# Two-layer trunk of SSD and attention mixers, memory attention and gated FFNs

A Trainium2 kernel in raw Bass, and a series of changes to it. Each change is traced through the code, then its result is given.

The kernel streams all projection and FFN weights as numbered units through a ring of four slots: SP loads `raw[u % RING]` once `unit_used` shows that unit u - 4 is finished, ScalarE rounds it to `hi`, and VectorE forms `lo` as the remainder. TensorE multiplies each unit in three products of high and low parts and accumulates in `acc`, two blocks in alternation. Between units the four compute engines walk the same `PLAN`, whose steps do the transposes, convolution, scan, attention and norms, those outside `NO_BANK` in four PSUM banks. Each bank use is ordered by `bank_full` and `bank_read` counts, and the results listed in `NAT` are copied by ScalarE into two `nat` buffers taken in turn by `NAT_ORDER`. Explicit semaphores order work across engines and, outside TensorE, dependent instructions on one engine.

## The inputs

The reference program's inputs, by name, type and shape:

~~~text
x: float32 [1, 256, 1024]
mem: float32 [1, 256, 1024]
mix_norm_g: float32 [2, 1024]
ffn_norm_g: float32 [2, 1024]
mem_norm_g: float32 [1024]
mem_w_kv: float32 [2, 1024, 1024]
mem_q_norm_g: float32 [2, 128]
mem_k_norm_g: float32 [2, 128]
ssd_w_in: float32 [1, 1024, 4632]
ssd_conv_w: float32 [1, 4, 2560]
ssd_conv_b: float32 [1, 2560]
ssd_dt_bias: float32 [1, 24]
ssd_a_log: float32 [1, 24]
ssd_d: float32 [1, 24]
ssd_norm_g: float32 [1, 1536]
ssd_w_out: float32 [1, 2048, 1024]
sb_w_in: float32 [1, 1024, 5120]
sb_q_norm_g: float32 [1, 128]
sb_k_norm_g: float32 [1, 128]
sb_w_out: float32 [1, 2048, 1024]
ffn_w_gate_up: float32 [2, 1024, 5632]
ffn_w_down: float32 [2, 2816, 1024]
~~~

## The kernel

This version passes the check below. Parts that the changes do not touch are left out, as marked.

~~~python
from contextlib import ExitStack
import concourse.bass as bass
from concourse import mybir
P = 128
SEQ, D, MEM = 256, 1024, 256
TOK = SEQ // P
KT = D // P
MIX = 2 * D
MEM_W = MIX // 4
MEM_HEADS = 4
INNER = MIX - MEM_W
GROUPS, STATE, HP = 4, 128, 64
HEADS = INNER // HP
HPG = HEADS // GROUPS
GW = INNER // GROUPS
CONV = 4
CONV_DIM = INNER + 2 * GROUPS * STATE
SB_HEADS = INNER // P
FFN = ((-(-8 * D // 3) + 255) // 256) * 256
EPS = 1e-6
FT = CONV_DIM // P
MT = MIX // P
HT = FFN // P
SCALE = float(P) ** -0.5
RING = 4
COLS = 512
UNIT_KT = 4
QM0 = INNER + CONV_DIM
DTQ = (HEADS + MEM_W) // 2
XB = INNER
IN0 = [("dtq0", QM0, DTQ), ("dtq1", QM0 + DTQ, DTQ),
       ("B", XB + INNER, COLS), ("C", XB + INNER + COLS, COLS),
       ("xs0", XB, COLS), ("xs1", XB + COLS, COLS), ("xs2", XB + 2 * COLS, COLS),
       ("km0", 0, COLS), ("vm0", MEM_W, COLS), ("km1", 0, COLS), ("vm1", MEM_W, COLS),
       ("z0", 0, COLS), ("z1", COLS, COLS), ("z2", 2 * COLS, COLS)]
IN1 = [("qm1", 3 * INNER, COLS)] + [(f"k{j}", INNER + j * COLS, COLS) for j in range(3)] + \
      [b for j in range(3) for b in ((f"q{j}", j * COLS, COLS), (f"v{j}", 2 * INNER + j * COLS, COLS))]
FFN_BLOCKS = FFN // 256
OUT0_ROWS = [12, 0, 14, 2, 4, 6, 8, 10]
OUT1_ROWS = [12, 14, 0, 2, 4, 6, 8, 10]
DOWN_ROWS = list(range(0, HT, 2))
U_IN0 = 0
U_OUT0 = U_IN0 + 2 * len(IN0)
U_FFN0 = U_OUT0 + len(OUT0_ROWS)
U_DOWN0 = U_FFN0 + 2 * FFN_BLOCKS
# ... lines 46 to 49 left out
UNITS = U_DOWN1 + len(DOWN_ROWS)
U_SEG = 17
# ... lines 52 to 59 left out
GC = [(g, c) for g in range(GROUPS) for c in range(TOK)]
HEAD_NORMS = ["qm0", "km0", "km1", "qm1", "k0", "k1", "k2", "q0", "q1", "q2"]
PLAN = {u: [] for u in range(-1, UNITS)}
def _plan():
    def at(u, *steps):
        PLAN[u] += steps
    def block_end(name):
        names = [n for n, _, _ in IN0]
        if name in names:
            return U_IN0 + 2 * names.index(name) + 1
        return U_IN1 + 2 * [n for n, _, _ in IN1].index(name) + 1
    def input_transposes(u, p):
        at(u, *[("xT", p, t, h) for t in range(TOK) for h in range(2)])
    at(-1, ("par", 0))
    input_transposes(-1, 0)
    at(1, ("par", 1))
    at(2, ("dt",))
    at(5, ("cs",))
    at(6, ("memnorm",))
    at(8, ("csT",))
    at(5, ("hT", "qm0", 0), ("hT", "qm0", 1))
    for i, u in enumerate((6, 8, 10, 12, 14)):
        for h in range(2):
            at(u + h, ("xb", i, h))
            if i >= 3:
                continue
            at(u + h + 1, ("silu", i, h))
        if i == 0:
            at(7, ("memT", 0, 0), ("memT", 0, 1))
        elif i == 1:
            at(9, ("memT", 1, 0), ("memT", 1, 1))
        elif i == 2:
            at(11, ("Bn",))
        elif i == 3:
            at(12, ("G", 0), ("G", 1))
        if i >= 3:
            at(u + 1, ("xsn", i - 3, 0), ("xsn", i - 3, 1), ("silu", i, 0))
            if i == 3:
                at(u + 2, ("silu", i, 1))
# ... lines 99 to 108 left out
    def memory_attention(l, u_scores, u_p, u_o):
        for u, (hp, t) in zip(u_scores, [(0, 0), (0, 1), (1, 0), (1, 1)]):
            at(u, ("sc", l, hp, t))
            at(u + 1, ("pn", l, hp, t))
        for hp in range(2):
            at(u_p[2 * hp], ("pT", l, 2 * hp))
            at(u_p[2 * hp + 1], ("pT", l, 2 * hp + 1))
            at(u_o[hp], ("mo", l, hp))
        for steps in PLAN.values():
            if ("mo", l, 0) in steps and ("pT", l, 2) in steps:
                assert steps.index(("mo", l, 0)) < steps.index(("pT", l, 2))
# ... lines 120 to 139 left out
            at(u + 2 * i + 1, ("O", b - 1), ("O", b))
    for n in ("qm1", "k0", "k1", "k2", "q0", "q1", "q2"):
        at(block_end(n) + 2, ("hT", n, 0), ("hT", n, 1))
    k = block_end("qm1") + 4
    memory_attention(1, (k, k + 2, k + 2, k + 4), (k + 5, k + 5, k + 8, k + 8), (k + 6, k + 12))
    for n in HEAD_NORMS:
        at(block_end("dtq1" if n == "qm0" else n) + 1, ("hn", n))
    input_transposes(U_FFN1 - 1, 3)
_plan()
NO_BANK = ("gate", "silu", "seg", "segm", "pn", "dt", "memnorm", "sps", "zd", "hn")
EARLY, MIDDLE = ("seg", "pn", "zd", "sps", "hn"), ("segm",)
USES = {s: i for i, s in enumerate(s for u in sorted(PLAN) for s in PLAN[u] if s[0] not in NO_BANK)}
NAT = {"qm0": ("hT", "qm0", 1), "B": ("xb", 0, 1), "C": ("xb", 1, 1), "xs0": ("xb", 2, 1),
       "xs1": ("xb", 3, 1), "xs2": ("xb", 4, 1), "km0": ("hT", "km0", 1), "km1": ("hT", "km1", 1)}
NAT.update({n: ("hT", n, 1) for n in ("qm1", "k0", "k1", "k2", "q0", "q1", "q2")})
NAT_ORDER = list(NAT)
assert HEAD_NORMS == [n for n in NAT_ORDER if n[0] in "kq"]
CONV_TILES = [12, 16, 0, 4, 8]
def trunk(nc, x, mem, mix_norm_g, ffn_norm_g, mem_norm_g, mem_w_kv, mem_q_norm_g, mem_k_norm_g,
          ssd_w_in, ssd_conv_w, ssd_conv_b, ssd_dt_bias, ssd_a_log, ssd_d, ssd_norm_g, ssd_w_out,
          sb_w_in, sb_q_norm_g, sb_k_norm_g, sb_w_out, ffn_w_gate_up, ffn_w_down, out):
    F, R, I32 = mybir.dt.float32, mybir.dt.float32r, mybir.dt.int32
    ACT, ALU, AX = mybir.ActivationFunctionType, mybir.AluOpType, mybir.AxisListType
    ctx = ExitStack()
    with ctx:
        def sb(name, shape, dt=F):
            return ctx.enter_context(nc.sbuf_tensor(name, shape, dt))
        def under(specs):
            guards = [nc.sbuf_tensor(*s) for s in specs]
            made = [g.__enter__() for g in guards]
            for g in reversed(guards):
                g.__exit__(None, None, None)
            return made
        UW = UNIT_KT * COLS
# ... lines 174 to 189 left out
        ROWS_A, ROWS_B = 80 + 20 + 8, 16 + 12 + 6
# ... lines 191 to 196 left out
        def cols(n):
            taken[0] += n
            return small[:, taken[0] - n:taken[0]]
# ... lines 200 to 237 left out
        def qmT(l, h):
            return qmT0[:, h:h + 2, :] if l == 0 else hg[h // 2].rearrange("p (a b) t -> p a (b t)", a=2)
        acc = [[ctx.enter_context(nc.psum_tensor(f"acc{i}{j}", [P, COLS], F)) for j in range(2)]
               for i in range(2)]
        bank = [ctx.enter_context(nc.psum_tensor(f"bank{i}", [P, COLS], F)) for i in range(4)]
        cs_rows = nc.dram_tensor("cs_rows", (TOK * GROUPS, HPG * P), F, kind="Internal").ap()
        sems = {}
        def S(name):
            if name not in sems:
                sems[name] = ctx.enter_context(nc.semaphore(name))
            return sems[name]
# ... lines 249 to 253 left out
        bank_read = [S(f"bank_read{i}") for i in range(4)]
        def col_unit(w, c0, width, half):
            rows = w[half * UNIT_KT * P:(half + 1) * UNIT_KT * P, c0:c0 + width]
            return rows.rearrange("(t p) n -> p t n", p=P)
        def gate_up_unit(l, j, half):
            return [col_unit(ffn_w_gate_up[l], g * FFN + j * 256, 256, half) for g in range(2)]
        def row_unit(w, kt):
            return w[kt * P:(kt + 2) * P, :].rearrange("(t p) n -> p t n", p=P)
        SRC = []
        for name, c0, width in IN0:
            w = mem_w_kv[int(name[2])] if name[1:2] == "m" else ssd_w_in[0]
            SRC += [(col_unit(w, c0, width, h), UNIT_KT * width) for h in range(2)]
        SRC += [(row_unit(ssd_w_out[0], kt), UW) for kt in OUT0_ROWS]
        SRC += [(gate_up_unit(0, j, h), UW) for j in range(FFN_BLOCKS) for h in range(2)]
        SRC += [(row_unit(ffn_w_down[0], kt), UW) for kt in DOWN_ROWS]
        SRC += [(col_unit(sb_w_in[0], c0, w_, h), UNIT_KT * w_) for _, c0, w_ in IN1 for h in range(2)]
        SRC += [(row_unit(sb_w_out[0], kt), UW) for kt in OUT1_ROWS]
        SRC += [(gate_up_unit(1, j, h), UW) for j in range(FFN_BLOCKS) for h in range(2)]
        SRC += [(row_unit(ffn_w_down[1], kt), UW) for kt in DOWN_ROWS]
        LANDED = []
        for u, (src, _) in enumerate(SRC):
            LANDED.append((LANDED[u - RING] if u >= RING else 0) + 16 * (2 if isinstance(src, list) else 1))
        ENDS = {}
        for i, (name, _, width) in enumerate(IN0):
            ENDS[U_IN0 + 2 * i + 1] = ("block", A_IN0 + i, name, width)
        for i, (name, _, width) in enumerate(IN1):
            ENDS[U_IN1 + 2 * i + 1] = ("block", A_IN1 + i, name, width)
        for l, (u, a) in enumerate(((U_FFN0, A_FFN0), (U_FFN1, A_FFN1))):
            for j in range(FFN_BLOCKS):
                ENDS[u + 2 * j + 1] = ("ffn", a + j, l, j)
        for i, (u, a) in enumerate(((U_FFN0, A_OUT0), (U_IN1, A_DOWN0), (U_FFN1, A_OUT1), (UNITS, A_DOWN1))):
            ENDS[u - 1] = ("rows", a, i)
        done_before, total = {}, 0
        for u in sorted(ENDS):
            kind, a = ENDS[u][:2]
            done_before[a] = total
            total += 3 if kind == "rows" else 1
        def wait_acc(eng, u, j, rows_j=None):
            kind, a = ENDS[u][:2]
            if j == (3 if kind == "rows" else 1):
                eng.wait_ge(unit_used, u + 1)
            else:
                eng.wait_ge(acc_done, done_before[a] + j + 1)
        ROWS_AT = [A_OUT0, A_DOWN0, A_OUT1, A_DOWN1]
        MODE = {}
# ... lines 299 to 303 left out
        for a in range(A_DOWN1 + 2):
            if a not in MODE:
                n_col[a % 2] += TOK
            col_free[a] = n_col[a % 2]
        def wait_acc_read(eng, a, j):
            eng.wait_ge(acc_free[a % 2], col_free[a] - TOK + j + 1)
        def T(step):
            return bank[USES[step] % 4]
        def wait_full(eng, step):
            eng.wait_ge(bank_full[USES[step] % 4], USES[step] // 4 + 1)
        def wait_read(eng, step):
            eng.wait_ge(bank_read[USES[step] % 4], USES[step] // 4 + 1)
        def filled(step, ins):
            ins.then_inc(bank_full[USES[step] % 4], 1)
        def read(step, ins):
            ins.then_inc(bank_read[USES[step] % 4], 1)
        BLOCK_ACC = {n: A_IN0 + i for i, (n, _, _) in enumerate(IN0)}
        BLOCK_ACC.update({n: A_IN1 + i for i, (n, _, _) in enumerate(IN1)})
        def natb(name):
            return nat[NAT_ORDER.index(name) % 2]
        def each(ap, n):
            return ap.unsqueeze(2).broadcast_to([P, ap.shape[1], n])
        def whole(ap, k):
            return ap.unsqueeze(1).broadcast_to([P, k, ap.shape[1]])
        def heads_of(c, g, n=HPG, first=0):
            at = c * HEADS + g * HPG + first
            return slice(at, at + n)
        def conv_w(j, ft):
            return vcol[:, j * FT + ft:j * FT + ft + 1]
        def conv_b(ft):
            return vcol[:, 80 + ft:81 + ft]
        MIX_G = ROWS_A + ROWS_B
        XT_GAIN = [MIX_G, ROWS_A, MIX_G + KT, ROWS_A + KT, 100]
        NORM_G = ROWS_A + 16
        MQ, MK, SQ_, SK_ = ROWS_A + 28, ROWS_A + 30, ROWS_A + 32, ROWS_A + 33
        def xt_index(step):
            if step[0] == "memT":
                return 4 + 2 * step[1] + step[2]
            _, p, t, h = step
            return (0 if p == 0 else 4 + 4 * p) + 2 * t + h
        def weights(h):
            c = slice(0, SEQ) if h % 2 == 0 else slice(SEQ, SEQ + P)
            return lsb[:, h // 2 % 2 * 2:h // 2 % 2 * 2 + 2, c]
        SC_ORDER = [(l, hp, t) for l in range(2) for hp in range(2) for t in range(TOK)]
        block = ctx.enter_context(nc.Block())
        @block.sync
        def _(sp):
            def x_in(t):
                for h in range(2):
                    c = slice(h * COLS, (h + 1) * COLS)
                    sp.dma_start(xr[:, t, c], x[0, t * P:(t + 1) * P, c]).then_inc(S(f"x_landed{t}{h}"), 16)
            def cs_out():
                wait_read(sp, ("csT",))
                sp.dma_start(cs_rows.rearrange("k (h t) -> (k h) t", h=HPG),
                             vrow[0:TOK * HEADS, 2, :]).then_inc(S("cs_rows_written"), 16)
            def decays_in(i):
                g, c = GC[i]
                sp.wait_ge(S("cs_rows_written"), 16)
                if i >= 3:
                    wait_full(sp, ("yd", *GC[i - 3]))
                k = c * GROUPS + g
                sp.dma_start(segs[i % 3].rearrange("p h t -> p (h t)"),
                             cs_rows[k:k + 1, :].broadcast_to([P, HPG * P])).then_inc(S(f"decays_landed{i % 3}"), 16)
            for u in range(UNITS):
# ... lines 368 to 373 left out
                if u >= RING:
                    sp.wait_ge(unit_used, u - RING + 1)
                srcs = src if isinstance(src, list) else [src]
                dst = raw[u % RING][:, 0:n].rearrange("p (t g n) -> p t g n", t=srcs[0].shape[1], g=len(srcs))
                for g, part in enumerate(srcs):
                    sp.dma_start(dst[:, :, g, :], part).then_inc(raw_landed[u % RING], 16)
                if u == 8 + RING:
                    cs_out()
# ... lines 382 to 384 left out
        def _(pool):
            nc.gpsimd.memset(ones[:], 1.0).then_inc(S("ones_made"), 1)
            pool.wait_ge(S("ones_made"), 1)
            for m, op, cm, step in ((ident, ALU.is_equal, 1, -1), (tle, ALU.is_ge, -1, 1),
                                    (tlt, ALU.is_gt, -1, 1), (tgt, ALU.is_gt, 1, -1)):
                nc.gpsimd.affine_select(out=m[:], in_=ones[:], compare_op=op, fill=0.0, base=0,
                                        pattern=[[step, P]], channel_multiplier=cm).then_inc(S("masks"), 1)
            for i, (full, rounded) in enumerate(((tgt, tgt_r), (ones, ones_r))):
                pool.wait_ge(S("masks"), 4 + i)
                nc.gpsimd.tensor_copy(rounded[:], full[:]).then_inc(S("masks"), 1)
            rows = [(0, 0, ssd_conv_w[0].rearrange("j (f p) -> (j f) p", p=P)),
# ... lines 396 to 400 left out
            for b, r, v in rows:
                pool.dma_start(vrow[r:r + v.shape[0], b, :], v).then_inc(S("vectors_landed"), 16)
            for dst, v in ((bias_b, ssd_dt_bias), (alog_b, ssd_a_log), (d_b, ssd_d)):
                pool.dma_start(dst, v.broadcast_to([P, HEADS])).then_inc(S("head_vectors_landed"), 16)
            nc.gpsimd.memset(xpad[:].rearrange("p c h n -> p (c h n)"), 0.0).then_inc(S("xpad_clear"), 1)
            pool.wait_ge(S("xpad_clear"), 1)
            def scan_inputs(g, c):
                if g == 0 and c == 0:
                    for j in range(3):
                        for t in range(TOK):
                            wait_read(pool, ("xsn", j, t))
                    pool.wait_ge(S("dtdte"), 1)
                if g:
                    wait_full(pool, ("yd", g - 1, c))
                xg = y[:, c, g * GW:(g + 1) * GW].rearrange("p (j e n) -> p j e n", e=2, n=HP)
                xp = xpad[:, c].rearrange("p (j e) n -> p j e n", e=2)
# ... lines 417 to 421 left out
                if c == 0:
                    if g:
                        wait_full(pool, ("st", g - 1))
                    nc.gpsimd.tensor_tensor(xdte[:].rearrange("p (h n) -> p h n", n=HP),
                                            y[:, 0, g * GW:(g + 1) * GW].rearrange("p (h n) -> p h n", n=HP),
                                            each(dte[:, heads_of(0, g)], HP), ALU.mult).then_inc(S("xdte"), 1)
                pool.wait_ge(S("xpad"), 2 * g + c + 1)
                pool.wait_ge(S("xdte"), g + 1)
                yg = y[:, c, g * GW:(g + 1) * GW].rearrange("p (h n) -> p h n", n=HP)
                nc.gpsimd.tensor_tensor(yg, yg, each(d_b[:, heads_of(0, g)], HP), ALU.mult).then_inc(S("skip"), 1)
            def diag_mask(v):
                return nc.gpsimd.tensor_tensor(v, v, whole(tlt[:], 2), ALU.mult)
            for u in range(-1, UNITS):
                for step in PLAN[u]:
                    kind = step[0]
                    if kind == "seg":
                        scan_inputs(step[1], step[2])
                    elif kind == "yo":
                        g = step[1]
                        wait_read(pool, ("yd", g, 1))
                        wait_read(pool, step)
                        yg = y[:, 1, g * GW:(g + 1) * GW]
                        nc.gpsimd.tensor_tensor(yg, yg, yoff[:], ALU.add).then_inc(S("y_whole"), 1)
                    elif kind == "zd":
                        wait_read(pool, ("z", step[1]))
                        diag_mask(spb[:, step[1] % 2].rearrange("p (b t) -> p b t", t=P)[:, 0:3:2, :]).then_inc(
                            S("sp_masked"), 1)
                    elif kind == "C":
                        pool.wait_ge(S("w_exp"), step[1] + 1)
                        diag_mask(weights(step[1])[:, :, 0:P]).then_inc(S("w_masked"), 1)
        @block.scalar
        def _(act):
            made = [0]
            def link(ins):
                made[0] += 1
                ins.then_inc(S("act_seq"), 1)
                act.wait_ge(S("act_seq"), made[0])
            def f(out_, in_, func=ACT.Copy, **k):
                return nc.scalar.activation(out_, in_, func, **k)
            act.dma_start(vrow[0:16, 2, :], mix_norm_g.rearrange("l (f p) -> (l f) p", p=P)).then_inc(S("gain_landed"), 16)
            act.preload_act_table_set("natural_log_exp_and_others")
            split_at = [0]
            def split_to(u):
                while split_at[0] < min(u, UNITS):
                    v = split_at[0]
                    n = SRC[v][1]
                    act.wait_ge(raw_landed[v % RING], LANDED[v])
                    f(hi[v % RING][:, 0:n], raw[v % RING][:, 0:n]).then_inc(hi_ready, 1)
                    split_at[0] += 1
            ssq_sums = [0]
            def sum_squares(p, src):
                i = ssq_sums[0]
                for t in range(TOK):
                    f(sq[:], src[:, t, :], ACT.Square, accum_out=ssq_x[:, t:t + 1]).then_inc(S("x_ssq"), 1)
                    act.wait_ge(S("x_ssq"), TOK * i + t + 1)
                ssq_sums[0] += 1
            def end_block(u, a, name, width):
                rs = rstd_x[4 if name[1:2] == "m" and name[0] in "kv" else (0 if u < U_OUT0 else 2)]
                if name == "dtq0":
                    act.wait_ge(S("rstd"), 1)
                if name == "km0":
# ... lines 483 to 485 left out
                if name in NAT_ORDER and NAT_ORDER.index(name) >= 2:
                    wait_full(act, NAT[NAT_ORDER[NAT_ORDER.index(name) - 2]])
                for t in range(TOK):
                    wait_acc(act, u, t)
# ... lines 490 to 514 left out
            def dt_scan():
                act.wait_ge(S("dt_biased"), 1)
                link(f(dta, dtv, ACT.Abs))
                link(f(dta, dta, ACT.Exp, scale=-1.0))
                f(dta, dta, ACT.Ln, bias=1.0).then_inc(S("dt_log"), 1)
                act.wait_ge(S("head_vectors_landed"), 48)
                f(alog_b, alog_b, ACT.Exp).then_inc(S("dt_log"), 1)
            def step_xT(step):
                i = xt_index(step)
                mem_ = step[0] == "memT"
                t, h = step[-2:]
                dst = (mT_hi if mem_ else aT_hi)[:, 4 * h:4 * h + 4, t * P:(t + 1) * P]
                act.wait_ge(S("hg"), i + 1)
                f(dst, hg[i % 2]).then_inc(S("aT_hi"), 1)
            def conv_first(i, h):
                step, n = ("xb", i, h), 2 * i + h
                ft = CONV_TILES[i] + 2 * h
                wait_full(act, step)
                if n >= 2:
                    act.wait_ge(S("conv_silu"), n - 1)
                for q in range(2):
                    last = f(conv[n % 2][:, q, :], T(step)[:, q * SEQ:(q + 1) * SEQ], ACT.Identity,
                             scale=conv_w(3, ft + q), bias=conv_b(ft + q))
                last.then_inc(S("conv_first"), 1)
            def conv_silu(i, h):
                wait_read(act, ("xb", i, h))
                if i >= 3 and h == 0:
                    wait_full(act, ("xsn", i - 3, 1))
                dst = bcT[:, 4 * i + 2 * h:4 * i + 2 * h + 2, :] if i < 2 else xsT[:, 2 * h:2 * h + 2, :]
                f(dst, conv[h][:], ACT.Silu).then_inc(S("conv_silu"), 1)
            def steps(step):
                kind = step[0]
                if kind in ("xT", "memT"):
# ... lines 548 to 553 left out
                elif kind == "cs":
                    wait_read(act, step)
                    f(dte, dte, ACT.Exp).then_inc(S("cs_exp"), 1)
                    f(ecs, cs[:, HEADS:2 * HEADS], ACT.Exp).then_inc(S("cs_exp"), 1)
                elif kind == "hT":
                    _, name, h = step
# ... lines 560 to 593 left out
                elif kind == "gate":
                    half = step[1]
                    if half == 0:
                        wait_acc_read(act, BLOCK_ACC["z0"], 1)
                        for t in range(TOK):
                            f(zs[:, t, 0:COLS], zs[:, t, 0:COLS], ACT.Silu).then_inc(S("z_silu"), 1)
                    for g in (2 * half, 2 * half + 1):
                        act.wait_ge(S("gated"), g + 1)
# ... lines 602 to 668 left out
            for u in range(-1, UNITS):
# ... lines 670 to 700 left out
                if u in ENDS:
# ... lines 702 to 704 left out
                    elif kind == "ffn":
# ... lines 706 to 708 left out
                        for t in range(TOK):
                            wait_acc(act, u, t)
                            f(sg[:, j % 2, t, :], acc[a % 2][t][:, 0:256], ACT.Silu,
                              scale=rstd_x[2 * l + 1][:, t:t + 1]).then_inc(S("gate_silu"), 1)
                for step in PLAN[u]:
                    if step[0] not in EARLY + MIDDLE:
# ... lines 715 to 722 left out
        def _(dve):
            made = [0]
            def link(ins):
                made[0] += 1
                ins.then_inc(S("dve_seq"), 1)
                dve.wait_ge(S("dve_seq"), made[0])
            v = nc.vector
            split_at = [0]
            def split_to(u):
                while split_at[0] < min(u, UNITS):
                    w = split_at[0]
                    n = SRC[w][1]
                    dve.wait_ge(hi_ready, w + 1)
                    v.tensor_tensor(lo[w % RING][:, 0:n], raw[w % RING][:, 0:n],
                                    hi[w % RING][:, 0:n].bitcast(F), ALU.subtract).then_inc(lo_ready, 1)
                    split_at[0] += 1
            def rsqrt(dst, ssq, n, count, done, nth):
                a, h, t = v8[:, 0:n], h8[:, 0:n], t8[:, 0:n]
                link(v.tensor_scalar(a, ssq, 1.0 / count, EPS, ALU.mult, ALU.add))
                link(v.tensor_scalar(t.bitcast(I32), a.bitcast(I32), 1, None, ALU.logical_shift_right))
                link(v.tensor_scalar(h, a, -0.5, None, ALU.mult))
                link(v.tensor_scalar(dst.bitcast(I32), t.bitcast(I32), -1.0, float(0x5f3759df), ALU.mult, ALU.add))
                for i in range(3):
                    link(v.tensor_tensor(t, dst, dst, ALU.mult))
                    link(v.tensor_tensor(t, t, h, ALU.mult))
# ... lines 748 to 752 left out
            def row_norm(p, i):
                dve.wait_ge(S("x_ssq"), TOK * i)
                rsqrt(rstd_x[p], ssq_x, 2, D, S("rstd"), i)
            def input_tile(first):
# ... lines 757 to 763 left out
                for h, step in enumerate(halves):
                    sl = (slice(None), slice(4 * h, 4 * h + 4), slice(t * P, (t + 1) * P))
                    dve.wait_ge(S("aT_hi"), xt_index(step) + 1)
                    read(step, v.tensor_tensor((mT_lo if mem_ else aT_lo)[sl], hg[h],
                                               (mT_hi if mem_ else aT_hi)[sl].bitcast(F), ALU.subtract))
            def steps(step):
                kind = step[0]
                if kind == "par" and step[1] == 0:
# ... lines 772 to 784 left out
                elif kind == "dt":
                    dve.wait_ge(S("head_vectors_landed"), 48)
                    for t in range(TOK):
                        wait_acc_read(dve, BLOCK_ACC["dtq0"], t)
                    b2 = dtv.rearrange("p (t h) -> p t h", t=TOK)
                    v.tensor_tensor(b2, b2, whole(bias_b, TOK), ALU.add).then_inc(S("dt_biased"), 1)
                    dve.wait_ge(S("dt_log"), 2)
                    link(v.scalar_tensor_tensor(dt, dtv, 0.0, dta, ALU.max, ALU.add))
# ... lines 793 to 795 left out
                elif kind == "cs":
# ... lines 797 to 799 left out
                    dve.wait_ge(S("cs_exp"), 2)
                    v.tensor_tensor(dte, dte, dt[:, 0:HEADS], ALU.mult).then_inc(S("dtdte"), 1)
                elif kind == "xb":
                    _, i, h = step
# ... lines 804 to 854 left out
                elif kind == "gate":
                    half = step[1]
                    if half == 0:
                        dve.wait_ge(S("z_silu"), TOK)
                    wait_acc_read(dve, BLOCK_ACC[("z1", "z2")[half]], 1)
                    dve.wait_ge(S("y_whole"), 2 * half + 2)
                    for g in (2 * half, 2 * half + 1):
                        s = slice(g * GW, (g + 1) * GW)
                        v.tensor_tensor(y[:, :, s], y[:, :, s], zs[:, :, s], ALU.mult).then_inc(S("gated"), 1)
                    dve.wait_ge(S("y_ssq"), TOK * 2 * (half + 1))
                    ryh = ry[:, 4 * half:4 * half + 4]
                    rsqrt(ryh, ssqy[:, 4 * half:4 * half + 4], 4, GW, S("y_rstd"), half + 1)
# ... lines 867 to 904 left out
                elif kind == "ffnT":
                    _, l, j = step
                    dve.wait_ge(S("uT_hi"), FFN_BLOCKS * l + j + 1)
                    s = slice(2 * j, 2 * j + 2)
                    read(step, v.tensor_tensor(uT_lo[:, s, :].rearrange("p k t -> p (k t)"), T(step)[:],
# ... lines 910 to 939 left out
            def head_norm(name):
                i = HEAD_NORMS.index(name)
                dve.wait_ge(S("squares"), i + 1)
                link(v.reduce_sum(ssq8, sq[:].rearrange("p (h n) -> p h n", n=P), axis=AX.X))
                rsqrt(r8, ssq8, 8, P, S("head_rstd"), i + 1)
                b = natb(name)[:].rearrange("p t (h n) -> p (t h) n", n=P)
                v.tensor_tensor(b, b, each(r8, P), ALU.mult).then_inc(S("nat_normed"), 1)
            for u in range(-1, UNITS):
                rows = u in ENDS and ENDS[u][0] == "rows"
                if u == -1 or rows:
# ... lines 950 to 954 left out
                    for t in range(TOK):
                        for h in range(2 if rows else 0):
                            wait_acc(dve, u, 2 * t + h)
                            xs_ = xr[:, t, h * COLS:(h + 1) * COLS]
                            v.tensor_tensor(xs_, acc[(ENDS[u][1] + t) % 2][h][:], xs_,
                                            ALU.add).then_inc(S("x_added"), 1)
                        if rows:
                            split_to(u + 2 + t)
# ... lines 963 to 994 left out
        def _(pe):
            mm = nc.tensor.matmul
            def begin(step):
                i = USES[step]
                if i >= 4:
                    pe.wait_ge(bank_read[i % 4], i // 4)
                return bank[i % 4]
            def tr(dst, src):
                return nc.tensor.transpose(dst, src, ident[:])
            def products(ps, stat_hi, stat_lo, mov_hi, mov_lo, first, last):
                mm(ps, stat_hi, mov_lo, start=first, stop=False)
                mm(ps, stat_hi, mov_hi, start=False, stop=False)
                return mm(ps, stat_lo, mov_hi, start=False, stop=last)
            def wait_acc_free(a, j):
                b = a - 2
                if b < 0:
                    return
                if b in MODE:
                    _, i, t = MODE[b]
                    pe.wait_ge(S("x_added"), 4 * i + 2 * t + j + 1)
                else:
                    wait_acc_read(pe, b, j)
            def col_products(u, a, half, t, width, act_hi, act_lo):
                s = u % RING
                pe.wait_ge(lo_ready, u + 1)
                if half == 0:
                    wait_acc_free(a, t)
                for k in range(UNIT_KT):
                    kt = half * UNIT_KT + k
                    tt, w = slice(t * P, (t + 1) * P), slice(k * width, (k + 1) * width)
                    last = products(acc[a % 2][t][:, 0:width], act_hi[:, kt, tt], act_lo[:, kt, tt],
                                    hi[s][:, w], lo[s][:, w], kt == 0, kt == KT - 1)
                return last
            def row_products(u, a, kt0, t, first, final, act_hi, act_lo):
                s = u % RING
                pe.wait_ge(lo_ready, u + 1)
                for h in range(2):
                    if first:
                        wait_acc_free(a + t, h)
                    for k in range(2):
                        tt, w = slice(t * P, (t + 1) * P), slice(k * D + h * COLS, k * D + (h + 1) * COLS)
                        last = products(acc[(a + t) % 2][h][:], act_hi[:, kt0 + k, tt], act_lo[:, kt0 + k, tt],
                                        hi[s][:, w], lo[s][:, w], first and k == 0, final and k == 1)
                    if final and (t, h) != (1, 1):
                        last.then_inc(acc_done, 1)
                return last
            def steps(step):
                kind = step[0]
                if kind in NO_BANK:
# ... lines 1044 to 1071 left out
                elif kind == "csT":
                    wait_read(pe, ("cs",))
                    last = nc.tensor.transpose(b[0:TOK * HEADS, 0:P], cs, ident[:])
                elif kind == "hT":
                    _, name, h = step
                    pe.wait_ge(S("nat_normed"), HEAD_NORMS.index(name) + 1)
                    for q in range(2):
                        for t in range(TOK):
# ... lines 1080 to 1131 left out
                elif kind == "sc":
                    _, l, hp, t = step
                    for h in range(2):
                        wait_read(pe, ("hT", f"km{l}", h))
                        wait_read(pe, ("hT", f"qm{l}", h))
                    for h in range(2):
                        hh = 2 * hp + h
# ... lines 1139 to 1163 left out
                elif kind == "z":
                    h = step[1]
                    for n in ("k", "q"):
                        wait_read(pe, ("hT", f"{n}{h // 4}", h % 4 // 2))
                    mm(b[:, 0:SEQ], kT[:, h, 0:P], qT[:, h, :], start=True, stop=True)
                    last = mm(b[:, SEQ:SEQ + P], kT[:, h, P:SEQ], qT[:, h, P:SEQ], start=True, stop=True)
# ... lines 1170 to 1189 left out
                    last = mm(b[:, P:SEQ], vn[:, 1, h * P:(h + 1) * P], w[:, SEQ:SEQ + P], start=False, stop=True)
                filled(step, last)
            def wait_acc_read_all(a):
                for t in range(TOK):
                    wait_acc_read(pe, a, t)
            def inputs_ready(p, t):
                for h in range(2):
                    wait_read(pe, ("memT", t, h) if p == 4 else ("xT", p, t, h))
            def column_phase(u0, a0, p, widths, memory=()):
                for i, width in enumerate(widths):
                    u, a = u0 + 2 * i, a0 + i
                    operand = (mT_hi, mT_lo) if i in memory else (aT_hi, aT_lo)
                    if i == 0:
                        inputs_ready(p, 0)
                        col_products(u, a, 0, 0, width, *operand)
                        for h in range(2):
                            steps(("xT", p, 1, h))
                        col_products(u + 1, a, 1, 0, width, *operand).then_inc(acc_done, 1)
                        inputs_ready(p, 1)
                        col_products(u, a, 0, 1, width, *operand).then_inc(unit_used, 1)
                        for step in PLAN[u]:
                            steps(step)
                        col_products(u + 1, a, 1, 1, width, *operand).then_inc(unit_used, 1)
                        for step in PLAN[u + 1]:
                            steps(step)
                        continue
                    if memory and i == min(memory):
                        for t in range(TOK):
                            inputs_ready(4, t)
                    for half in range(2):
                        last = col_products(u + half, a, half, 0, width, *operand)
                        if half == 1:
                            last.then_inc(acc_done, 1)
                        col_products(u + half, a, half, 1, width, *operand).then_inc(unit_used, 1)
                        for step in PLAN[u + half]:
                            steps(step)
            def row_phase(u0, a0, p, rows, needs, act_hi, act_lo):
                def part(i, t):
                    return row_products(u0 + i, a0, rows[i], t, i == 0, i == len(rows) - 1, act_hi, act_lo)
                n = len(rows)
                for i in range(n - 2):
                    for step in needs(rows[i]):
                        wait_read(pe, step)
                    part(i, 0)
                    part(i, 1).then_inc(unit_used, 1)
                    for step in PLAN[u0 + i]:
                        steps(step)
                for i in (n - 2, n - 1):
                    for step in needs(rows[i]):
                        wait_read(pe, step)
                    part(i, 0)
                part(n - 2, 1).then_inc(unit_used, 1)
                for h in range(2 if p else 0):
                    steps(("xT", p, 0, h))
                part(n - 1, 1).then_inc(unit_used, 1)
            def keep_warm(n):
                for _ in range(n):
                    mm(bank[3][:, 0:P], ones[:], ones[:], start=True, stop=True)
            pe.wait_ge(S("ones_made"), 1)
            keep_warm(7)
            for step in PLAN[-1]:
                if step[:1] + step[2:3] != ("xT", 1):
                    steps(step)
            keep_warm(10)
            column_phase(U_IN0, A_IN0, 0, [b[2] for b in IN0], [i for i, b in enumerate(IN0) if b[0][1:2] == "m"])
            row_phase(U_OUT0, A_OUT0, 1, OUT0_ROWS,
                      lambda kt: [("mo", 0, (kt - 12) // 2)] if kt >= 12 else [("yT", kt // 2)], oT_hi0, oT_lo0)
            column_phase(U_FFN0, A_FFN0, 1, [COLS] * FFN_BLOCKS)
            row_phase(U_DOWN0, A_DOWN0, 2, DOWN_ROWS, lambda kt: [("ffnT", 0, kt // 2)], uT_hi, uT_lo)
            column_phase(U_IN1, A_IN1, 2, [b[2] for b in IN1])
            row_phase(U_OUT1, A_OUT1, 3, OUT1_ROWS,
                      lambda kt: [("mo", 1, (kt - 12) // 2)] if kt >= 12 else [("O", kt), ("O", kt + 1)],
                      oT_hi1, oT_lo1)
            column_phase(U_FFN1, A_FFN1, 3, [COLS] * FFN_BLOCKS)
            row_phase(U_DOWN1, A_DOWN1, None, DOWN_ROWS, lambda kt: [("ffnT", 1, kt // 2)], uT_hi, uT_lo)
_INS = ["x", "mem", "mix_norm_g", "ffn_norm_g", "mem_norm_g", "mem_w_kv", "mem_q_norm_g", "mem_k_norm_g",
        "ssd_w_in", "ssd_conv_w", "ssd_conv_b", "ssd_dt_bias", "ssd_a_log", "ssd_d", "ssd_norm_g", "ssd_w_out",
        "sb_w_in", "sb_q_norm_g", "sb_k_norm_g", "sb_w_out", "ffn_w_gate_up", "ffn_w_down"]
def kernel(**inputs):
# ... lines 1269 to 1273 left out
    for name in _INS:
        a = np.ascontiguousarray(inputs[name])
        arrays[f"in_{name}"] = a
        args.append(nc.dram_tensor(f"in_{name}", a.shape, mybir.dt.from_np(a.dtype), kind="ExternalInput").ap())
    out = nc.dram_tensor("out", (1, SEQ, D), mybir.dt.float32, kind="ExternalOutput").ap()
# ... lines 1279 to 1281 left out
~~~

## The check

Each version is built for the chip and then run in the instruction-level simulator with its race detector on. The run must end, and the outputs must be finite and agree with the reference within bounds. A version can fail by a data race (a PSUM bank conflict among them), a semaphore race, a deadlock, NaN or inf, wrong values, a read of memory that it has not written, or a refusal by the build. The simulator fills memory that was never written with NaN and refuses most reads of bytes that still belong to an earlier tile.

## Change 1, to the kernel above

~~~diff
--- before.py
+++ after.py
@@ -83,7 +83,7 @@
             at(u + h, ("xb", i, h))
             if i >= 3:
                 continue
-            at(u + h + 1, ("silu", i, h))
+            at((u if i else 6) + h + 1, ("silu", i, h))
         if i == 0:
             at(7, ("memT", 0, 0), ("memT", 0, 1))
         elif i == 1:
@@ -149,7 +149,7 @@
 NO_BANK = ("gate", "silu", "seg", "segm", "pn", "dt", "memnorm", "sps", "zd", "hn")
 EARLY, MIDDLE = ("seg", "pn", "zd", "sps", "hn"), ("segm",)
 USES = {s: i for i, s in enumerate(s for u in sorted(PLAN) for s in PLAN[u] if s[0] not in NO_BANK)}
-NAT = {"qm0": ("hT", "qm0", 1), "B": ("xb", 0, 1), "C": ("xb", 1, 1), "xs0": ("xb", 2, 1),
+NAT = {"B": ("xb", 0, 1), "qm0": ("hT", "qm0", 1), "C": ("xb", 1, 1), "xs0": ("xb", 2, 1),
        "xs1": ("xb", 3, 1), "xs2": ("xb", 4, 1), "km0": ("hT", "km0", 1), "km1": ("hT", "km1", 1)}
 NAT.update({n: ("hT", n, 1) for n in ("qm1", "k0", "k1", "k2", "q0", "q1", "q2")})
 NAT_ORDER = list(NAT)
@@ -273,6 +273,16 @@
         LANDED = []
         for u, (src, _) in enumerate(SRC):
             LANDED.append((LANDED[u - RING] if u >= RING else 0) + 16 * (2 if isinstance(src, list) else 1))
+        ADDED = [u for u0 in (U_FFN0, U_FFN1) for u in range(u0 + 2, u0 + 2 * FFN_BLOCKS + len(DOWN_ROWS), 3)]
+        ADDED_AT = {}
+        for u in ADDED:
+            src = SRC[u][0]
+            ADDED_AT[u] = sum(16 * (2 if isinstance(SRC[w][0], list) else 1) for w in ADDED if w <= u and w % RING == u % RING)
+        def wait_lo(eng, u):
+            if u in ADDED_AT:
+                eng.wait_ge(S(f"lo_added{u % RING}"), ADDED_AT[u])
+            else:
+                eng.wait_ge(lo_ready, sum(w not in ADDED_AT for w in range(u + 1)))
         ENDS = {}
         for i, (name, _, width) in enumerate(IN0):
             ENDS[U_IN0 + 2 * i + 1] = ("block", A_IN0 + i, name, width)
@@ -431,7 +441,16 @@
                 nc.gpsimd.tensor_tensor(yg, yg, each(d_b[:, heads_of(0, g)], HP), ALU.mult).then_inc(S("skip"), 1)
             def diag_mask(v):
                 return nc.gpsimd.tensor_tensor(v, v, whole(tlt[:], 2), ALU.mult)
+            def add_weights(w):
+                pool.wait_ge(S("minus_hi"), ADDED.index(w) + 1)
+                src, n = SRC[w]
+                srcs = src if isinstance(src, list) else [src]
+                dst = lo[w % RING][:, 0:n].rearrange("p (t g n) -> p t g n", t=srcs[0].shape[1], g=len(srcs))
+                for g, part in enumerate(srcs):
+                    pool.dma_start(dst[:, :, g, :], part, accum_op=ALU.add).then_inc(S(f"lo_added{w % RING}"), 16)
             for u in range(-1, UNITS):
+                if u + 3 in ADDED_AT:
+                    add_weights(u + 3)
                 for step in PLAN[u]:
                     kind = step[0]
                     if kind == "seg":
@@ -467,6 +486,9 @@
                     n = SRC[v][1]
                     act.wait_ge(raw_landed[v % RING], LANDED[v])
                     f(hi[v % RING][:, 0:n], raw[v % RING][:, 0:n]).then_inc(hi_ready, 1)
+                    if v in ADDED_AT:
+                        act.wait_ge(hi_ready, v + 1)
+                        f(lo[v % RING][:, 0:n], hi[v % RING][:, 0:n].bitcast(F), scale=-1.0).then_inc(S("minus_hi"), 1)
                     split_at[0] += 1
             ssq_sums = [0]
             def sum_squares(p, src):
@@ -732,6 +754,9 @@
                 while split_at[0] < min(u, UNITS):
                     w = split_at[0]
                     n = SRC[w][1]
+                    if w in ADDED_AT:
+                        split_at[0] += 1
+                        continue
                     dve.wait_ge(hi_ready, w + 1)
                     v.tensor_tensor(lo[w % RING][:, 0:n], raw[w % RING][:, 0:n],
                                     hi[w % RING][:, 0:n].bitcast(F), ALU.subtract).then_inc(lo_ready, 1)
@@ -1016,7 +1041,7 @@
                     wait_acc_read(pe, b, j)
             def col_products(u, a, half, t, width, act_hi, act_lo):
                 s = u % RING
-                pe.wait_ge(lo_ready, u + 1)
+                wait_lo(pe, u)
                 if half == 0:
                     wait_acc_free(a, t)
                 for k in range(UNIT_KT):
@@ -1027,7 +1052,7 @@
                 return last
             def row_products(u, a, kt0, t, first, final, act_hi, act_lo):
                 s = u % RING
-                pe.wait_ge(lo_ready, u + 1)
+                wait_lo(pe, u)
                 for h in range(2):
                     if first:
                         wait_acc_free(a + t, h)
~~~

The `lo` part of every third FFN unit is formed by a ScalarE negation and an accumulating GpSimd DMA counted on a semaphore per ring slot, and `B` and `qm0` swap places in `NAT`. Two things are to be checked: whether each `lo_added{u % RING}` counts only one unit's DMAs at a time, and whether `end_block` for `C` can wait for `("xb", 0, 1)` without a cycle.

Units of `ADDED` that share a slot lie at least 12 apart: 38, 50 and 62 use slot 2 and are awaited at 32, 64 and 80. Pool's DMA for unit 50 needs `minus_hi`, hence ScalarE's split, hence the raw bytes, which SP loads only at `unit_used` 47. TensorE posts 47 after unit 46, eight units past its wait for unit 38. So all that counts toward 32 has landed before a DMA that counts toward 64 is issued. The two DMAs of a gate unit are awaited together. For other units `wait_lo` counts only units outside `ADDED_AT`, which is what VectorE posts.

`NAT_ORDER` begins `B`, `qm0`, `C`, so `C`, ending at unit 7, waits for `("xb", 0, 1)`. That step is in `PLAN[7]`, issued by TensorE right after unit 7's products, which `wait_acc` needs anyway. It transposes what ScalarE stored for `B` at unit 5. By the printed plan it is bank use 10 and follows `("cs",)`, use 6, whose read ScalarE awaited in its `cs` step of unit 5. No cycle forms.

Verdict: it passes the check.

Result: the version passed the check.

## Change 2, to the kernel above

~~~diff
--- before.py
+++ after.py
@@ -83,7 +83,7 @@
             at(u + h, ("xb", i, h))
             if i >= 3:
                 continue
-            at(u + h + 1, ("silu", i, h))
+            at((u if i else 6) + h + 1, ("silu", i, h))
         if i == 0:
             at(7, ("memT", 0, 0), ("memT", 0, 1))
         elif i == 1:
@@ -149,7 +149,7 @@
 NO_BANK = ("gate", "silu", "seg", "segm", "pn", "dt", "memnorm", "sps", "zd", "hn")
 EARLY, MIDDLE = ("seg", "pn", "zd", "sps", "hn"), ("segm",)
 USES = {s: i for i, s in enumerate(s for u in sorted(PLAN) for s in PLAN[u] if s[0] not in NO_BANK)}
-NAT = {"qm0": ("hT", "qm0", 1), "B": ("xb", 0, 1), "C": ("xb", 1, 1), "xs0": ("xb", 2, 1),
+NAT = {"B": ("xb", 0, 1), "qm0": ("hT", "qm0", 1), "C": ("xb", 1, 1), "xs0": ("xb", 2, 1),
        "xs1": ("xb", 3, 1), "xs2": ("xb", 4, 1), "km0": ("hT", "km0", 1), "km1": ("hT", "km1", 1)}
 NAT.update({n: ("hT", n, 1) for n in ("qm1", "k0", "k1", "k2", "q0", "q1", "q2")})
 NAT_ORDER = list(NAT)
~~~

The entries `B` and `qm0` of `NAT` swap places, which exchanges their `nat` buffers, and the unit of the first `silu` steps is written as a constant. Two things are to be checked: whether ScalarE's wait in `end_block` for `C` on `("xb", 0, 1)` is met without work ScalarE has yet to do, and whether each `nat` buffer is rewritten only after its previous block's transposes.

`B` is units 4 and 5, `C` units 6 and 7. `C` stays entry 2 of `NAT_ORDER` and `B` is now entry 0, so ScalarE waits at unit 7 for `("xb", 0, 1)`. TensorE issues that step after unit 7's products; the `silu` step ahead of it in `PLAN[7]` is in `NO_BANK`, and `memT` comes after it. Its input was stored by ScalarE at unit 5. Its bank, use 10 in the printed plan, last held `("cs",)`, use 6, and ScalarE's own `cs` step in `PLAN[5]` already waited for that read. All ScalarE work it needs is done. The constant gives 7 and 8, as u = 6 did.

`natb` takes the index modulo 2: `nat[0]` serves `B`, `C`, `xs1`, `km0`, and `nat[1]` serves `qm0`, `xs0`, `xs2`, `km1`. From index 2 on, `end_block` waits for the entry two places back, the previous owner of the same buffer. The step named is the second half. Matmuls, transposes included, complete in program order (the Trainium skill, "TensorE: Matmul & The Clock Gate"), so the first half is finished too. `xs0`, at unit 9, follows `qm0`'s transposes of unit 5.

Verdict: it passes the check.

Result: the version passed the check.

## Change 3, on top of change 1

~~~diff
--- before.py
+++ after.py
@@ -28,8 +28,8 @@
 QM0 = INNER + CONV_DIM
 DTQ = (HEADS + MEM_W) // 2
 XB = INNER
-IN0 = [("dtq0", QM0, DTQ), ("dtq1", QM0 + DTQ, DTQ),
-       ("B", XB + INNER, COLS), ("C", XB + INNER + COLS, COLS),
+IN0 = [("B", XB + INNER, COLS), ("dtq0", QM0, DTQ), ("dtq1", QM0 + DTQ, DTQ),
+       ("C", XB + INNER + COLS, COLS),
        ("xs0", XB, COLS), ("xs1", XB + COLS, COLS), ("xs2", XB + 2 * COLS, COLS),
        ("km0", 0, COLS), ("vm0", MEM_W, COLS), ("km1", 0, COLS), ("vm1", MEM_W, COLS),
        ("z0", 0, COLS), ("z1", COLS, COLS), ("z2", 2 * COLS, COLS)]
@@ -73,17 +73,16 @@
     at(-1, ("par", 0))
     input_transposes(-1, 0)
     at(1, ("par", 1))
-    at(2, ("dt",))
-    at(5, ("cs",))
-    at(6, ("memnorm",))
+    at(4, ("dt",))
+    at(6, ("cs",))
+    at(7, ("hT", "qm0", 0), ("hT", "qm0", 1), ("memnorm",))
     at(8, ("csT",))
-    at(5, ("hT", "qm0", 0), ("hT", "qm0", 1))
-    for i, u in enumerate((6, 8, 10, 12, 14)):
+    for i, u in enumerate((2, 8, 10, 12, 14)):
         for h in range(2):
             at(u + h, ("xb", i, h))
             if i >= 3:
                 continue
-            at((u if i else 6) + h + 1, ("silu", i, h))
+            at(u + h + 1, ("silu", i, h))
         if i == 0:
             at(7, ("memT", 0, 0), ("memT", 0, 1))
         elif i == 1:
@@ -149,7 +148,7 @@
 NO_BANK = ("gate", "silu", "seg", "segm", "pn", "dt", "memnorm", "sps", "zd", "hn")
 EARLY, MIDDLE = ("seg", "pn", "zd", "sps", "hn"), ("segm",)
 USES = {s: i for i, s in enumerate(s for u in sorted(PLAN) for s in PLAN[u] if s[0] not in NO_BANK)}
-NAT = {"B": ("xb", 0, 1), "qm0": ("hT", "qm0", 1), "C": ("xb", 1, 1), "xs0": ("xb", 2, 1),
+NAT = {"qm0": ("hT", "qm0", 1), "B": ("xb", 0, 1), "C": ("xb", 1, 1), "xs0": ("xb", 2, 1),
        "xs1": ("xb", 3, 1), "xs2": ("xb", 4, 1), "km0": ("hT", "km0", 1), "km1": ("hT", "km1", 1)}
 NAT.update({n: ("hT", n, 1) for n in ("qm1", "k0", "k1", "k2", "q0", "q1", "q2")})
 NAT_ORDER = list(NAT)
~~~

Block `B` moves to the front of `IN0`, its `xb` and `silu` steps move earlier, the `dt`, `cs`, `qm0` and `memnorm` steps move later, and `NAT` returns to its former order. Two things are to be checked: whether ScalarE is ordered after the write of `rstd_x[0]` when `end_block` handles `B`, and whether `vcol` holds the convolution weights before `conv_first` reads them.

`B` is now entry 0 of `IN0`, so its block ends at unit 1, and `dtq0` ends at unit 3. Both lie below `U_OUT0`, which is 28, so for both `end_block` picks `rstd_x[0]`. VectorE writes that in `rsqrt`, which posts `rstd`. ScalarE's wait is `if name == "dtq0":` followed by `act.wait_ge(S("rstd"), 1)`. In the version it starts from, `dtq0` ended at unit 1, and its wait covered every later block that takes `rstd_x[0]`. Now iteration 1 takes `B` and asks `wait_acc` for `acc_done` 1 and `unit_used` 2. Those counts show that products of `aT_hi` and `aT_lo` are finished. Both operands come from `hg`, and the row factor enters only when the accumulator is read. The `rstd` wait comes two iterations later.

`("par", 1)` stays in `PLAN[1]`, while `("xb", 0, 0)` moves from `PLAN[6]` to `PLAN[2]`. There `conv_first` reads `vcol` columns 72, 73, 92 and 93. That read is in iteration 2, after `B`'s, so the first place is met first: ScalarE reads `rstd_x[0]` without an order against VectorE's write.

Verdict: it fails with a data race.

Result: the version failed with a data race.

~~~text
RaceCondition: Single-core race (core 0)
READ(small) without proper synchronization with prior op WRITE(small) which is DVE instruction #25, but this READ is only synchronized with DVE instructions through #11.
Prior Instruction I-1699 : DVE TensorScalarPtr wait:S[dve_seq]>=12 out=[dt.float32@small_set+362:[[480, 128], [1, 2]]] in=[dt.float32@small_set+404:[[480, 128], [1, 2]], 1.5, dt.float32@small_set+362:[[480, 128], [1, 2]]] op0=AluOpType.add reverse0=False op1=AluOpType.mult reverse1=False apply_transpose=False is_tensor_scalar_addr=False is_scalar_tensor_tensor=True is_tensor_tensor_scan=False negate_second_output=False  update:S[rstd]++1
[cut]
~~~
